# A change to a kernel

A Trainium2 kernel in raw Bass. Each change is traced through the code before it is run; then its result is given, and at the end why.

## The inputs

From the reference program:

~~~python
D_MODEL = 1024
BATCH = 1
SEQ = 1024
DEPTH = 1
N_META = 16
GRID_W = 64
HEAD_DIM = 64
N_Q_HEADS = 8
N_KV_HEADS = 2
GQA_GROUP = N_Q_HEADS // N_KV_HEADS
ATTN_WIDTH = N_Q_HEADS * HEAD_DIM
KV_WIDTH = N_KV_HEADS * HEAD_DIM
FOURIER_GROUPS = 8
FOURIER_GROUP_DIM = 64
FOURIER_WIDTH = FOURIER_GROUPS * FOURIER_GROUP_DIM
MIX_WIDTH = FOURIER_WIDTH + ATTN_WIDTH
IN_WIDTH = 2 * FOURIER_WIDTH + ATTN_WIDTH + 2 * KV_WIDTH + ATTN_WIDTH
SPLIT_POINTS = (FOURIER_WIDTH, 2 * FOURIER_WIDTH, 2 * FOURIER_WIDTH + ATTN_WIDTH,
                2 * FOURIER_WIDTH + ATTN_WIDTH + KV_WIDTH,
                2 * FOURIER_WIDTH + ATTN_WIDTH + 2 * KV_WIDTH)
Q_BLOCK = 128
ROPE_THETA = 10000.0
AXIS_ROT_DIM = HEAD_DIM // 2
AXIS_N_FREQ = AXIS_ROT_DIM // 2
EPS = 1e-6
PLE_DIM = 256
D_MIX = D_MODEL
RET_HEADS = 4
RET_HEAD_DIM = 128
RET_WIDTH = RET_HEADS * RET_HEAD_DIM
RET_CHUNK = 128
MLA_HEADS = 8
MLA_NOPE_DIM = 64
MLA_ROPE_DIM = 32
MLA_V_DIM = 64
MLA_Q_LORA = 384
def setup_inputs(seed=0):
    out = dict(first_inputs(seed))
    for name, value in second_inputs(seed + 1).items():
        if name != "x":
            out[name + "_2"] = value
    return out
def setup_inputs(seed=0):
    import zlib
    import numpy as np
    out = dict(_drawn_inputs(seed))
    spreads = {}
    factors = {'b_fmix': 3.725,
     'q_norm_g': 8.0,
     'k_norm_g': 8.0,
     'mla_q_norm_2': 7.703,
     'mla_kv_norm_2': 5.123,
     'ple_norm_2': 3.581,
     'b_ple_gate_2': 8.0,
     'ret_gn_w_2': 8.0}
    for name, (base, spread) in spreads.items():
        noise = np.random.default_rng([zlib.crc32(name.encode()), seed]).standard_normal(out[name].shape)
        drawn = base * np.exp(spread * noise) if base else spread * noise
        out[name] = __import__('jax').numpy.asarray(drawn.astype(out[name].dtype))
    for name, factor in factors.items():
        out[name] = (out[name] * factor).astype(out[name].dtype)
    return out
~~~

## The kernel

This version passes the check below. Parts that the changes do not touch are left out, as marked.

~~~python
from contextlib import ExitStack
import numpy as np
import concourse.bass as bass
from concourse import mybir
F32 = mybir.dt.float32
F32R = mybir.dt.float32r
BF16 = mybir.dt.bfloat16
I32 = mybir.dt.int32
ALU = mybir.AluOpType
ACT = mybir.ActivationFunctionType
AX = mybir.AxisListType
P = 128
T = 1024
META = 16
L = T + META
# ... lines 16 to 20 left out
NL = L // 2
# ... lines 22 to 29 left out
HALF = 512
# ... lines 31 to 33 left out
    at = len(LOADS)
# ... lines 35 to 56 left out
class Signal:
    def __init__(self, sem, step):
        self.sem, self.step, self.value, self.at, self.counted = sem, step, 0, {}, False
    def up(self, *names):
        self.value += self.step
        for n in names:
            assert not self.counted or self.at[n] == self.value, n
            self.at[n] = self.value
        return self.sem, self.step
    def on(self, name):
        return self.sem, self.at[name] if self.counted else self.at.get(name, self.step)
    def now(self):
        return self.sem, self.value
class Counting:
    def then_inc(self, sem, by):
        return self
    def wait_ge(self, sem, value):
        return self
# ... lines 75 to 78 left out
def two_block_kernel(nc, xT, pT, pos, slabs, cols, squares, rope1, dft, wf, cd, outT):
    with ExitStack() as ctx:
        base = 16512
        top = 207 * 1024
        def at(name, shape, dt, kb):
            size = int(np.prod(shape[1:])) * (2 if dt == BF16 else 4)
            assert int(kb * 1024) + size <= top, (name, kb, size)
            return nc.alloc_sbuf_tensor_at(name, shape, dt, offset=base + int(kb * 1024))
# ... lines 87 to 95 left out
        SQC = at("sqc", [P, 4, P], F32, 24.5)
        TINY = at("tiny", [P, 64], F32, 26.5)
        ONE = at("one", [P, 1], F32, 26.75)
        TOK = at("tok", [P, 56], F32, 26.78125)
        GSQ = at("gsq", [P, KT], F32, 24.4375)
        GG = TINY[:, 48:56]
        XH = at("xh", [P, KT, L], F32R, 27)
        XL = at("xl", [P, KT, L], F32R, 59.5)
# ... lines 104 to 110 stand in the diff
        SIN1 = at("sin1", [P, L], F32, 162.5)
        GT = at("gt", [P, KT, T], F32, 166.75)
        RS = at("rs", [P, L], F32, 199)
        RBM = at("rbm", [P, P], F32, 204)
        GTH = [at(f"gth{j}", [P, T], F32, (199, 162.5)[j]) for j in range(2)]
# ... lines 116 to 123 left out
        GB = at("gb", [P, MT5, 512], F32, 37)
        QSB = at("qsb", [P, NL], F32, 203.5)
        PSB = at("psb", [P, NL], F32, 162.5)
        PTH = [at(f"pth{j}", [P, 8, HALF], F32R, 27 + 32 * j) for j in range(2)]
        PTL = [at(f"ptl{j}", [P, 8, HALF], F32R, 43 + 32 * j) for j in range(2)]
# ... lines 129 to 136 stand in the diff
        SMC = at("smc", [P, 2, 4 * META], F32, 203)
        OT = [at(f"ot{j}", [P, HALF], F32, 162.75 + 2 * j) for j in range(2)]
        MH = at("mh", [P, KT, T], F32R, 27)
        ML = at("ml", [P, KT, T], F32R, 59)
        H = at("h", [P, KT, T], F32, 92)
# ... lines 142 to 175 left out
        LTH = at("lth", [P, 8, HALF], F32R, 108)
        LTL = at("ltl", [P, 8, HALF], F32R, 172)
# ... lines 178 to 181 left out
        MOT = at("mot", [P, HALF], F32, 200)
# ... lines 183 to 185 left out
        SQ4 = at("sq4", [P, 4, HALF], F32, 140)
# ... lines 187 to 197 left out
        PL = at("pl", [P, 2, T], F32R, 148)
# ... lines 199 to 202 left out
        PS = [ctx.enter_context(nc.psum_tensor(f"ps{n}", [P, 2, HALF], F32)) for n in "abcd"]
        A, B, C, Dp = range(4)
        MUL, ADD, SUB, MAX = ALU.mult, ALU.add, ALU.subtract, ALU.max
        psum = signal("psum_written")
        acted = signal("act_written")
        vec = signal("dve_written")
        pooled = signal("pool_written")
# ... lines 210 to 215 left out
        def load(e, name, dst, src):
            e.dma_start(dst, src).then_inc(*landed[name].up("all"))
# ... lines 218 to 232 left out
        def project(e, s, blocks, xh, xl, outs, name, hi=None, lo=None, m=P, used=True):
            j = s % 2
            e.wait_ge(*pooled.on(("split", s)))
            total = 3 * len(blocks)
            n = 0
            for blk, kt in blocks:
                wh, wl = WH[j][:, blk * P:blk * P + m], WL[j][:, blk * P:blk * P + m]
                for pas, (lw, xx) in enumerate(((wh, xh), (wh, xl), (wl, xh))):
                    if pas == 0 and hi is not None:
                        e.wait_ge(*hi(kt))
# ... lines 243 to 249 left out
        def split(e, s):
# ... lines 251 to 254 left out
            e.tensor_tensor(WH[j][:, :], RAW[:, j, :], ONE[:, 0:1].to_broadcast([P, 1024]), MUL
                            ).then_inc(*pooled.up(("high", s)))
            e.wait_ge(*pooled.on(("high", s)))
            e.tensor_tensor(WL[j][:, :], RAW[:, j, :], WH[j][:, :], SUB).then_inc(*pooled.up(("split", s)))
        def token_sums(e, pair, tile, rhs, w, name, meta=False, bank=0, first=True, last=True):
            n = 9 if meta else 8
            for c in range(n):
                rows = P if c < 8 else META
# ... lines 263 to 265 left out
        def token_root(e, pair, n, w, name, meta=False, off=0):
# ... lines 267 to 273 left out
        def token_reciprocal(e, w, name, meta=False, off=0):
# ... lines 275 to 280 left out
        def repeat(e, src, w, rb, name, meta=False):
# ... lines 282 to 287 left out
        def spread(e, pair, rb, name, meta=None):
# ... lines 289 to 293 left out
        def place_all(e, pair, src, name, meta=None):
# ... lines 295 to 330 left out
        def act_norm1(e):
# ... lines 332 to 334 left out
            for kt in range(KT):
                e.wait_ge(*landed[f"x{kt}"].on("all"))
                if kt >= 3:
                    e.wait_ge(*vec.on(("x sum", kt - 2)))
                dst = TMP[4] if kt == 0 else TMP[kt % 2]
                e.activation(dst[:, :], X[:, kt, :], ACT.Square).then_inc(*acted.up(("x sq", kt)))
            e.wait_ge(*landed["cols"].on("all"))
# ... lines 342 to 345 left out
            e.activation(RS[:, 0:T], both(C), ACT.Copy).then_inc(*acted.up("x rs"))
            for m in range(KT):
                e.wait_ge(*vec.on(("x norm", m)))
                e.activation(XH[:, m, :], TMP[2 + m % 2][:, :], ACT.Copy).then_inc(*acted.up(("x high", m)))
        def pe_norm1(e):
            e.wait_ge(*vec.on(("x sum", KT - 1)))
            e.wait_ge(*landed["squares"].on("all"))
# ... lines 353 to 355 left out
        def dve_norm1(e):
            fg = COLS[:, COL["final_g"]:COL["final_g"] + 8]
            e.wait_ge(*landed["cols"].on("all"))
            e.tensor_tensor(GSQ[:, :], fg, fg, MUL)
            e.tensor_tensor(GG, fg, COLS[:, COL["pre_mix"]:COL["pre_mix"] + 8], MUL).then_inc(*vec.up("gains"))
            for kt in range(1, KT):
                e.wait_ge(*acted.on(("x sq", kt)))
                if kt > 1:
                    e.wait_ge(*vec.on(("x sum", kt - 1)))
                e.tensor_tensor(TMP[4][:, :], TMP[4][:, :], TMP[kt % 2][:, :], ADD).then_inc(*vec.up(("x sum", kt)))
# ... lines 366 to 378 left out
        def pool_norm1(e):
            e.memset(ONE[:, :], 1.0).then_inc(*pooled.up("one"))
            e.wait_ge(*pooled.on("one"))
            split(e, 0)
            split(e, 1)
            for m in range(KT):
                if low_on_pool(m):
                    e.wait_ge(*acted.on(("x high", m)))
                    e.tensor_tensor(XL[:, m, :], TMP[2 + m % 2][:, :], XH[:, m, :], SUB
                                    ).then_inc(*pooled.up(("x low", m)))
# ... lines 389 to 391 left out
        def dve_f_in(e):
            x_ready(e)
            e.memset(FT[:, :, L:L + 2], 0.0).then_inc(*vec.up("ft zero"))
# ... lines 395 to 400 left out
        def pe_f_in(e):
            for j in range(4):
# ... lines 403 to 406 left out
                project(e, S_IN1 + j, full, xh, xl, thirds(*((A, C), (B, Dp))[j % 2]), ("f_in", j),
                        hi=lambda kt: acted.on(("x high", kt)), lo=x_low)
        norm_pair = [C, C, Dp, C, Dp]
        def act_head_in(e, j):
            e.wait_ge(*psum.on(("head", j)))
            if j >= 1:
                e.wait_ge(*vec.on(("turned", j - 1)))
# ... lines 414 to 425 left out
        def act_head_norm(e, j):
# ... lines 427 to 432 left out
            repeat(e, TOK[:, 0:18], 2, rsk[:, 0:T], ("head repeat", j), meta=j == 0)
        def pe_head_norm(e, j):
# ... lines 435 to 442 left out
            token_sums(e, pair, sqt, SQC[:, 2, 0:P:HD], 2, ("head sums", j), meta=j == 0)
            e.wait_ge(*acted.on(("head repeat", j)))
            spread(e, pair, rsk[:, 0:T], ("head spread", j), meta=Dp if j == 0 else None)
        def dve_turn(e, j):
            w, g = (L, "k_g") if j == 0 else (T, "q_g")
            e.wait_ge(*acted.on(("head in", j)))
            if j == 0:
                e.wait_ge(*landed["cos1"].on("all"))
                e.wait_ge(*landed["sin1"].on("all"))
# ... lines 452 to 459 left out
            t.then_inc(*vec.up(("turned", j)))
            e.wait_ge(*vec.on(("turned", j)))
            e.tensor_tensor(t1[:, 0:w], t1[:, 0:w], t2[:, 0:w], ADD).then_inc(*vec.up(("sum turned", j)))
        def dve_head_norm(e, j):
            pair, out = norm_pair[j], K1 if j == 0 else Q1[:, j - 1, :]
            e.wait_ge(*acted.on(("head root", j)))
            token_reciprocal(e, 2, ("head rstd", j), meta=j == 0)
            e.wait_ge(*vec.on(("sum turned", j)))
            e.wait_ge(*psum.on(("head spread", j)))
            if j == 0:
                e.tensor_tensor(K1[:, T:L], t1[:, T:L], PS[Dp][:, 0, 0:META], MUL)
                out = K1[:, 0:T]
            e.tensor_tensor(out, t1[:, 0:T], both(pair), MUL).then_inc(*vec.up(("heads", j)))
        def pe_heads(e):
# ... lines 474 to 477 left out
            e.wait_ge(*acted.on("v1"))
# ... lines 479 to 486 left out
                project(e, S_IN1 + 5 + j, full, xh, xl, halves((A, B)[(j - 1) % 2]), ("head", j))
                if j >= 2:
                    pe_head_norm(e, j - 1)
        def act_heads(e):
            act_head_in(e, 0)
# ... lines 492 to 497 stand in the diff
            for j in range(2, 5):
                act_head_norm(e, j - 1)
                act_head_in(e, j)
        def dve_heads(e):
# ... lines 502 to 514 left out
        def act_gate(e, m):
            if m == 0:
                x_ready(e)
            if m == 1:
                e.wait_ge(*vec.on(("turned", 4)))
# ... lines 520 to 523 left out
        def dve_gate(e, m):
            e.wait_ge(*acted.on(("gate", m)))
            e.scalar_tensor_tensor(out=GT[:, m, :], in0=GTH[m % 2][:, :], scalar=1.0, in1=both((A, B)[m % 2]),
                                   op0=ADD, op1=MUL).then_inc(*vec.up(("gate", m)))
        def pe_mixes(e):
            e.wait_ge(*vec.on(("heads", 3)))
            e.wait_ge(*landed["wf"].on("all"))
            e.wait_ge(*landed["cd"].on("all"))
# ... lines 532 to 542 left out
        def dve_fold(e):
            e.wait_ge(*vec.on(("heads", 4)))
            e.tensor_tensor(FE[:, :, 0:NM], FT[:, :, 0:NM], FT[:, :, L:L - NM:-1], ADD)
            e.tensor_tensor(FO[:, :, 0:NM], FT[:, :, 0:NM], FT[:, :, L:L - NM:-1], SUB).then_inc(*vec.up("ft folded"))
# ... lines 547 to 550 left out
            for a in range(2):
                for h in range(2):
                    rows = slice(64 * h, 64 * h + 64)
                    t = e.tensor_copy(WBD[rows, a, :, 64 * h:64 * h + 64],
                                      PS[C][rows, a, :].rearrange("p (j two c) -> p j two c", two=2, c=64)[:, :, h, :])
# ... lines 556 to 566 left out
        def pe_fourier(e):
# ... lines 568 to 577 left out
            e.wait_ge(*landed["ct"].on("all"))
            e.wait_ge(*landed["st"].on("all"))
            for n in range(8):
# ... lines 581 to 583 left out
                c0, cn = h * (NL // 2), NL // 2
                for a, (G_, TB) in enumerate(((GA, CT), (GB, ST))):
                    for mt in range(MT5):
                        w = min(P, NM - mt * P)
                        t = e.matmul(PS[p][:, a, 0:cn], lhsT=G_[0:w, mt, dt * P:dt * P + P],
                                     rhs=TB[0:w, mt, c0:c0 + cn], start=mt == 0, stop=mt == MT5 - 1,
                                     skip_group_check=True)
                t.then_inc(*psum.up(("four", n)))
        def act_fourier(e):
            e.wait_ge(*vec.on(("gate", 7)))
            for mt in range(MT5):
                w = min(P, NM - mt * P)
                e.wait_ge(*psum.on(("mixed", mt)))
                e.activation(GA[0:w, mt, :], PS[four_pair(mt)][0:w, 0, :], ACT.Copy)
                e.activation(GB[0:w, mt, :], PS[four_pair(mt)][0:w, 1, :], ACT.Copy).then_inc(*acted.up(("mixed", mt)))
            for kv in range(2):
                mine, rest = slice(64 * kv, 64 * kv + 64), slice(64 - 64 * kv, 128 - 64 * kv)
                if kv == 0:
                    e.wait_ge(*vec.on(("heads", 0)))
                e.activation(KHH[kv][mine, :], K1[mine, :], ACT.Copy).then_inc(*acted.up(("k high", kv)))
                e.activation(KHH[kv][rest, :], K1[mine, :], ACT.Copy).then_inc(*acted.up(("k both", kv)))
            for n in range(8):
# ... lines 606 to 609 left out
                e.activation(QSB[:, 0:cn], PS[four_pair(MT5 + n)][:, 1, 0:cn], ACT.Copy
                             ).then_inc(*acted.up(("four", n)))
        def dve_fourier(e):
            for kv in range(2):
                mine, rest = slice(64 * kv, 64 * kv + 64), slice(64 - 64 * kv, 128 - 64 * kv)
                e.wait_ge(*acted.on(("k high", kv)))
                e.tensor_tensor(KLL[kv][mine, :], K1[mine, :], KHH[kv][mine, :], SUB)
                e.tensor_tensor(KLL[kv][rest, :], K1[mine, :], KHH[kv][mine, :], SUB).then_inc(*vec.up(("k low", kv)))
            for n in range(8):
                dt, h = divmod(n, 2)
                c0, cn = h * (NL // 2), NL // 2
                p = PS[four_pair(MT5 + n)]
                k0 = META - 1 if h == 0 else 0
                k1 = cn if h == 0 else cn - 1
                e.wait_ge(*acted.on(("four", n)))
                e.scalar_tensor_tensor(out=PSB[:, 0:cn], in0=p[:, 0, 0:cn], scalar=col("b_fmix", dt), in1=QSB[:, 0:cn],
                                       op0=ADD, op1=SUB).then_inc(*vec.up(("four minus", n)))
                r0 = c0 + 1 + k0 - META
                seg = GT[:, dt, r0:r0 + cn - k0]
                e.wait_ge(*vec.on(("four minus", n)))
                e.scalar_tensor_tensor(out=seg, in0=PSB[:, k0:cn], scalar=0.5, in1=seg, op0=MUL, op1=MUL)
                e.scalar_tensor_tensor(out=PSB[:, cn:2 * cn], in0=p[:, 0, 0:cn], scalar=col("b_fmix", dt),
                                       in1=QSB[:, 0:cn], op0=ADD, op1=ADD).then_inc(*vec.up(("four", n)))
                seg = GT[:, dt, T - (c0 + k1):T - (c0 + 1) + 1]
                e.wait_ge(*vec.on(("four", n)))
                e.scalar_tensor_tensor(out=seg, in0=PSB[:, cn + k1 - 1:cn - 1:-1], scalar=0.5, in1=seg,
                                       op0=MUL, op1=MUL).then_inc(*vec.up(("four gated", n)))
        NU, NG = 64, 16
        LAG, AHEAD = 3, 7
        MXM, NB, RSA, RSM, RI = (TINY[:, 4 * n:4 * n + 4] for n in range(1, 6))
# ... lines 640 to 662 stand in the diff
            mine, rest = slice(64 * s, 64 * s + 64), slice(64 - 64 * s, 128 - 64 * s)
            if n >= 2:
                e.wait_ge(*psum.on(("s", 8 * n - 9)))
                e.wait_ge(*psum.on(("meta s", 2 * n - 3)))
            e.tensor_scalar(QST[s][mine, :], Q1[mine, tile, :], 1.0, None, MUL).then_inc(*vec.up(("q high", n)))
            e.wait_ge(*vec.on(("q high", n)))
            e.tensor_tensor(QST[s][rest, :], Q1[mine, tile, :], QST[s][mine, :], SUB).then_inc(*vec.up(("q", n)))
        def pe_meta_scores(e, g):
# ... lines 671 to 677 stand in the diff
                c0 = (4 * (g % 2) + v) * P
                o = PS[Dp][:, 0, v * META:v * META + META]
                e.matmul(o, lhsT=QST[s][:, c0:c0 + P], rhs=KHH[s][:, T:L], start=True, stop=False,
                         skip_group_check=True)
                t = e.matmul(o, lhsT=QST[s][:, c0:c0 + P], rhs=KLL[s][:, T:L], start=False, stop=True,
                             skip_group_check=True)
            t.then_inc(*psum.up(("meta s", g)))
        def pe_scores(e, u):
# ... lines 686 to 691 left out
            for h in range(2):
                c = slice(h * HALF, h * HALF + HALF)
# ... lines 694 to 697 left out
        def pe_turns(e, u):
            e.wait_ge(*pooled.on(("p", u)))
            for h in range(2):
                if u >= 1:
                    e.wait_ge(*vec.on(("p low", u - 1, h)))
                for kt in range(4):
                    c = (4 * h + kt) * P
# ... lines 705 to 728 stand in the diff
        def pe_attention(e):
            pe_values_in(e)
            e.wait_ge(*vec.on("v low"))
            e.wait_ge(*acted.on(("k both", 1)))
            pe_meta_scores(e, 0)
            pe_scores(e, 0)
            for u in range(NU + AHEAD):
                g, phase = divmod(u - AHEAD, 4)
                if g >= 0 and phase == 1:
                    pe_meta_turn(e, g)
                if 0 <= u - LAG < NU:
                    pe_turns(e, u - LAG)
                if u + 1 < NU:
                    pe_scores(e, u + 1)
                if g >= 0 and phase < 3:
                    pe_values(e, g, phase)
                if u % 4 == 1 and u < NU - 4:
                    pe_meta_scores(e, u // 4 + 1)
        def act_exps(e, u):
            v, g = u % 4, u // 4
            e.wait_ge(*vec.on(("bias", u)))
            if u >= 4:
                e.wait_ge(*psum.on(("turned", u - 4, 1)))
# ... lines 752 to 758 stand in the diff
            v, g = u % 4, u // 4
            for h in range(2):
                e.wait_ge(*psum.on(("turned", u, h)))
                if v == 0 and h == 0 and g >= 2:
                    e.wait_ge(*psum.on(("out", g - 2)))
                e.activation(PTH[g % 2][:, 4 * h:4 * h + 4, v * P:v * P + P],
                             PS[C][:, h, :].rearrange("p (k q) -> p k q", q=P), ACT.Copy
                             ).then_inc(*acted.up(("p high", u, h)))
        def act_meta_scores(e, g):
            e.wait_ge(*psum.on(("meta s", g)))
            if g >= 2:
                e.wait_ge(*vec.on(("meta max", g - 2)))
            e.activation(SMC[:, g % 2, :], PS[Dp][:, 0, 0:4 * META], ACT.Copy).then_inc(*acted.up(("meta s", g)))
        def act_attention(e):
            act_values_in(e)
            act_meta_scores(e, 0)
            for u in range(NU + AHEAD):
                g, phase = divmod(u - AHEAD, 4)
                if 0 <= u - LAG < NU:
                    act_parts(e, u - LAG)
                if u < NU:
                    act_exps(e, u)
                if g >= 0 and phase == 1:
# ... lines 782 to 794 stand in the diff
        def dve_meta_max(e, g):
            e.wait_ge(*acted.on(("meta s", g)))
            e.tensor_reduce(MXT[:, 4 * (g % 2):4 * (g % 2) + 4], SMC[:, g % 2, :].rearrange("p (a b) -> p a b", b=META),
                            AX.X, MAX).then_inc(*vec.up(("meta max", g)))
        def dve_maxima(e, u):
            v, g = u % 4, u // 4
            e.wait_ge(*psum.on(("s", u)))
            e.tensor_reduce(MXM[:, v:v + 1], both(u % 2), AX.X, MAX).then_inc(*vec.up(("max", u)))
            e.wait_ge(*vec.on(("max", u)))
            e.tensor_scalar(NB[:, v:v + 1], MXM[:, v:v + 1], MXT[:, 4 * (g % 2) + v:4 * (g % 2) + v + 1], -scale1,
                            MAX, MUL).then_inc(*vec.up(("bias", u)))
# ... lines 806 to 812 stand in the diff
            v, g = u % 4, u // 4
            for h in range(2):
                e.wait_ge(*acted.on(("p high", u, h)))
                e.tensor_tensor(PTL[g % 2][:, 4 * h:4 * h + 4, v * P:v * P + P],
                                PS[C][:, h, :].rearrange("p (k q) -> p k q", q=P),
# ... lines 818 to 832 stand in the diff
            dve_meta_max(e, 0)
            for u in range(NU + AHEAD):
                g, phase = divmod(u - AHEAD, 4)
                if u < NU and u % 16 == 5:
                    dve_stage(e, 2 * (u // 16) + 1)
                if u < NU - 16 and u % 16 == 13:
                    dve_stage(e, 2 * (u // 16) + 2)
                if u < NU:
                    dve_maxima(e, u)
                if 0 <= u - 1 < NU:
# ... lines 843 to 863 stand in the diff
            return ML[:, kt, c:c + n]
        def act_split_half(e, src, h, name):
            for m in range(KT):
                e.activation(half(MH[:, m, :], h), half(src[:, m, :], h), ACT.Copy).then_inc(*acted.up((name, "high", m, h)))
        def dve_split_half(e, src, h, name):
            for m in range(KT):
                e.wait_ge(*acted.on((name, "high", m, h)))
                e.tensor_tensor(half(ML[:, m, :], h), half(src[:, m, :], h), half(MH[:, m, :], h), SUB
# ... lines 872 to 878 left out
        def dve_angles(e, inv, pi, ang, kround, red, name):
            e.tensor_scalar(ang, pi, col(inv), None, MUL).then_inc(*vec.up((name, 0)))
            e.wait_ge(*vec.on((name, 0)))
            e.tensor_scalar(kround, ang, 1.0 / TWO_PI, MAGIC, MUL, ADD).then_inc(*vec.up((name, 1)))
            e.wait_ge(*vec.on((name, 1)))
            e.tensor_scalar(kround, kround, MAGIC, None, SUB).then_inc(*vec.up((name, 2)))
            for n, c in enumerate((C1, C2, C3)):
                e.wait_ge(*vec.on((name, 2 + n)))
                e.scalar_tensor_tensor(out=red, in0=kround, scalar=-c, in1=ang if n == 0 else red, op0=MUL, op1=ADD
# ... lines 888 to 900 left out
        def pe_out1(e):
            for n in range(16):
# ... lines 903 to 905 left out
                project(e, S_OUT1 + n, full, mh, ml, [(quarter(n), h * HALF, HALF)], ("out1", n),
                        hi=lambda kt: acted.on(("mix1", "high", kt, h)), lo=lambda kt: vec.on(("mix1", "low", kt, h)))
# ... lines 908 to 911 left out
            for h in range(2):
                for j, (pair, name) in enumerate(((A, "rk"), (B, "rv"))):
                    e.wait_ge(*vec.on(("h1", 12 + 2 * j + h)))
                    project(e, S_RET + j, full, mh, ml, [(PS[pair][:, h, :], h * HALF, HALF)],
                            (name, 0) if h else (name, "first half"), hi=lambda kt: acted.on(("n2 high", kt, h)),
# ... lines 917 to 922 left out
            e.wait_ge(*vec.on(("acc1", 8 * h + 7)))
            half_sums(e, C, ACC1, h, ("h sums1", h))
            half_sums(e, Dp, ACC2, h, ("h sums2", h))
        def pe_h_spread(e, h):
            e.wait_ge(*vec.on(("r12", h)))
# ... lines 928 to 934 stand in the diff
            act_split_half(e, GT, 0, "mix1")
            act_split_half(e, GT, 1, "mix1")
            for n in range(16):
                h, m = divmod(n, 8)
                e.wait_ge(*vec.on(("h1", n)))
# ... lines 940 to 965 left out
        def act_n2(e, m, h):
            e.wait_ge(*vec.on(("n2", m, h)))
            e.activation(half(MH[:, m, :], h), half(N1[m % 2], h), ACT.Copy).then_inc(*acted.up(("n2 high", m, h)))
        R1, R12 = TOK[:, 0:8], TOK[:, 8:16]
        def n2_low(m, h):
            return (pooled if h == 1 and low_on_pool(m) else vec).on(("n2 low", m, h))
        def dve_out1(e):
            dve_split_half(e, GT, 0, "mix1")
            dve_split_half(e, GT, 1, "mix1")
            for n in range(16):
                h, m = divmod(n, 8)
                e.wait_ge(*psum.on(("out1", n)))
                e.wait_ge(*landed[f"h{m}"].on("all"))
                e.tensor_tensor(half(H[:, m, :], h), half(H[:, m, :], h), quarter(n), ADD).then_inc(*vec.up(("h1", n)))
                if n == 2:
                    e.wait_ge(*landed["pos"].on("all"))
# ... lines 982 to 1002 left out
                else:
                    e.wait_ge(*vec.on(("acc1", n - 1)))
                    e.tensor_tensor(half(ACC1, h), half(ACC1, h), half(RS1, n % 2), ADD)
                    e.scalar_tensor_tensor(out=half(ACC2, h), in0=half(RS1, n % 2), scalar=GSQ[:, m:m + 1],
                                           in1=half(ACC2, h), op0=MUL, op1=ADD).then_inc(*vec.up(("acc1", n)))
# ... lines 1008 to 1016 left out
        def dve_h_roots(e, h):
# ... lines 1018 to 1025 left out
            e.reciprocal(r12, r12).then_inc(*vec.up(("r12 over", h)))
            e.wait_ge(*vec.on(("r12 over", h)))
# ... lines 1028 to 1041 left out
        def pool_out1(e):
            for m in range(KT):
                if low_on_pool(m):
                    e.wait_ge(*acted.on(("n2 high", m, 1)))
                    e.tensor_tensor(half(ML[:, m, :], 1), half(N1[m % 2], 1), half(MH[:, m, :], 1), SUB
                                    ).then_inc(*pooled.up(("n2 low", m, 1)))
# ... lines 1048 to 1055 left out
        def pe_retention(e, h):
# ... lines 1057 to 1071 left out
            t.then_inc(*psum.up(("rk turned", h)))
# ... lines 1073 to 1079 left out
            t.then_inc(*psum.up(("rv turned", h)))
# ... lines 1081 to 1102 left out
        def act_retention(e, h):
# ... lines 1104 to 1108 left out
            e.activation(RRAW[:, :], both(A), ACT.Copy, scale=ret_scale).then_inc(*acted.up(("rk in", h)))
            e.wait_ge(*psum.on(("rv", h)))
            e.activation(RV[:, :], both(B), ACT.Copy).then_inc(*acted.up(("rv in", h)))
            e.wait_ge(*psum.on(("rq", h)))
            e.wait_ge(*vec.on(("rk crossed", h)))
            e.activation(RRAW[:, :], both(A), ACT.Copy).then_inc(*acted.up(("rq in", h)))
            e.wait_ge(*psum.on(("rv turned", h)))
            e.activation(flat(RVN), both(Dp), ACT.Copy).then_inc(*acted.up(("rvn", h)))
            e.wait_ge(*psum.on(("rg", h)))
            if h == 0:
                e.wait_ge(*landed[f"spill{KT - 1}"].on("all"))
# ... lines 1120 to 1122 left out
        def dve_turn2(e, dst, h, name):
# ... lines 1124 to 1128 left out
            e.tensor_tensor(dst[:, :], dst[:, :], RT1[:, :], ADD).then_inc(*vec.up((name, h)))
        def dve_retention(e, h):
# ... lines 1131 to 1138 left out
            e.wait_ge(*psum.on(("rk turned", h)))
# ... lines 1140 to 1144 left out
            if h == 0:
                e.wait_ge(*landed["rx"].on("all"))
# ... lines 1147 to 1161 left out
        def pe_latents(e):
            for n in range(6):
# ... lines 1164 to 1189 left out
                if n == 4:
                    e.wait_ge(*vec.on("q sq sum"))
                    e.wait_ge(*vec.on(("gn mean", 3)))
                    token_sums(e, C, LSQ[0], SQC[:, 1, 0:1], 1, "q sums")
            e.wait_ge(*vec.on("kv sq sum"))
# ... lines 1195 to 1198 left out
            e.wait_ge(*vec.on("kv rstd"))
            place_all(e, Dp, TOK[:, 36:44], "kv spread")
        def act_latents(e):
            e.wait_ge(*vec.on(("ret out", RH - 1)))
            load(e, "pos2", PI2[:, :], pos.broadcast_to((P, T)))
            for n in range(6):
# ... lines 1205 to 1209 left out
                else:
                    e.activation(KRR[:, :], both(p), ACT.Copy).then_inc(*acted.up(("lora", n)))
# ... lines 1212 to 1226 left out
            e.wait_ge(*psum.on("kv sums"))
# ... lines 1228 to 1233 left out
            for j in range(2):
                e.activation(QKS[j][2][64:96, :], KRR[64:96, :], ACT.Copy).then_inc(*acted.up(("kr high", j)))
            e.wait_ge(*vec.on("kr low"))
            load(e, "mask", CMF[:, :, :], squares[4:5].rearrange("n p c -> p n c"))
        def dve_head_mean(e, n):
            e.wait_ge(*psum.on(("gn mean", n)))
            e.tensor_tensor(MX[:, n, :], MX[:, n, :], both(C), SUB).then_inc(*vec.up(("gn mean", n)))
# ... lines 1241 to 1247 left out
        def dve_latents(e):
            mla = [TAB[n][:, :] for n in range(3)]
            for n in range(6):
# ... lines 1251 to 1257 left out
                if n == 2:
                    e.wait_ge(*landed["pos2"].on("all"))
# ... lines 1260 to 1263 left out
                if n == 4:
                    e.wait_ge(*acted.on(("lora", 2)))
                    e.tensor_tensor(LSQ[0][:, :], LSQ[0][:, :], LSQ[1][:, :], ADD).then_inc(*vec.up("q sq two"))
                    e.wait_ge(*vec.on("q sq two"))
                    e.tensor_tensor(LSQ[0][:, :], LSQ[0][:, :], LSQ[2][:, :], ADD).then_inc(*vec.up("q sq sum"))
# ... lines 1269 to 1271 left out
            e.tensor_tensor(LSQ[3][:, :], LSQ[3][:, :], LSQ[4][:, :], ADD).then_inc(*vec.up("kv sq sum"))
            e.wait_ge(*acted.on("kv root"))
# ... lines 1274 to 1291 left out
            e.tensor_tensor(LT[0][64:96, :], KRR[96:128, :], SIN3[96:128, :], MUL).then_inc(*vec.up("kr parts"))
            e.wait_ge(*vec.on("kr parts"))
            e.tensor_tensor(KRR[64:96, :], KRR[64:96, :], LT[0][64:96, :], ADD).then_inc(*vec.up("kr"))
# ... lines 1295 to 1299 left out
            e.wait_ge(*landed["mask"].on("all"))
            e.tensor_copy(CMB[:, 0, :], CMF[:, 0, :])
            e.tensor_copy(CMB[:, 1, :], SQC[:, 0, :]).then_inc(*vec.up("mask"))
# ... lines 1303 to 1338 left out
        def dve_query_turned(e, h):
            e.wait_ge(*vec.on(("q prod", h)))
            e.tensor_tensor(MQ[64:96, :], MQ[64:96, :], MQ[96:128, :], ADD).then_inc(*vec.up(("q turned", h)))
        def act_key_parts(e, h):
# ... lines 1343 to 1345 left out
            e.activation(QKS[h % 2][2][0:64, :], MKV[0:64, :], ACT.Copy).then_inc(*acted.up(("k high2", h)))
# ... lines 1347 to 1350 left out
        def act_query_parts(e, h):
            e.wait_ge(*vec.on(("q turned", h)))
            e.activation(QKS[h % 2][0][0:MQK, :], MQ[0:MQK, :], ACT.Copy).then_inc(*acted.up(("q high2", h)))
# ... lines 1354 to 1367 left out
        def act_mla_values(e, h):
            e.wait_ge(*psum.on(("v2", h)))
            e.activation(VS2[h % 2][:, :, 0:64], v2_turned, ACT.Copy).then_inc(*acted.up(("v2", h)))
        def dve_mla_values(e, h):
            e.wait_ge(*acted.on(("v2", h)))
            e.tensor_tensor(VS2[h % 2][:, :, 64:128], v2_turned, VS2[h % 2][:, :, 0:64], SUB).then_inc(*vec.up(("v2", h)))
# ... lines 1374 to 1452 left out
        def pe_mla_out(e, U):
# ... lines 1454 to 1460 left out
            for kt in range(nk):
                c0 = max(0, kt - 4 * g) * P
# ... lines 1463 to 1466 left out
        def act_mla_out(e, U):
            h = U // 8
            mine, rest = slice(64 * (h % 2), 64 * (h % 2) + 64), slice(64 - 64 * (h % 2), 128 - 64 * (h % 2))
# ... lines 1470 to 1473 left out
        def dve_mla_out(e, U):
            h, g = U // 8, U % 8 // 4
            mine = slice(64 * (h % 2), 64 * (h % 2) + 64)
# ... lines 1477 to 1549 left out
        def pe_out2(e):
            for n in range(16):
# ... lines 1552 to 1556 left out
                project(e, S_OUT2 + n, full, mh, ml, [(quarter(n), h * HALF, HALF)], ("out2", n),
                        hi=lambda kt: acted.on(("mix2", "high", kt, h)), lo=lambda kt: vec.on(("mix2", "low", kt, h)))
# ... lines 1559 to 1696 left out
        def pe_up_first(e):
            for h in range(2):
                for j, (pair, name) in enumerate(((A, "gate2"), (B, "up2"), (C, "gate2"), (Dp, "up2"))):
# ... lines 1700 to 1703 left out
                    project(e, S_FFN + 4 * h + j, full, mh, ml, [(PS[pair][:, h, :], h * HALF, HALF)],
                            (name, 0, j // 2) if h else (name, "first half", j // 2),
                            hi=lambda kt: acted.on(("n3 high", kt, h)), lo=lambda kt: vec.on(("n3 low", kt, h)))
# ... lines 1707 to 1795 left out
        def pe_end(e):
            for m in range(8):
# ... lines 1798 to 1802 left out
                project(e, S_PLEP + m // 4, [(2 * (m % 4), 0), (2 * (m % 4) + 1, 1)],
                        lambda kt, c, n: PH[:, kt, c:c + n], lambda kt, c, n: PL[:, kt, c:c + n], halves(p), ("ple", m),
                        hi=lambda kt: acted.on(("p high", kt)), lo=lambda kt: vec.on(("p low2", kt)), used=m % 4 == 3)
# ... lines 1806 to 1809 left out
            for n in range(16):
# ... lines 1811 to 1817 left out
                project(e, S_PLEG + m, full, lambda kt, c, n: GH[:, kt, c:c + n], lambda kt, c, n: GL[:, kt, c:c + n],
                        [(PS[m % 3][:, h, :], h * HALF, HALF)], ("ple gate", m, h),
                        hi=lambda kt: acted.on(("h3 high", kt, h)), lo=lambda kt: vec.on(("h3 low", kt, h)), used=h == 1)
# ... lines 1821 to 2093 left out
    vec = {"zeta": zeta, "gch": gch, "inv_ret": inv_ret[:, None], "inv_mla": inv_mla[:, None],
           "sgn_ret": half[:, None], "sgn_mla": sgn_mla[:, None], "eps": np.full((P, 1), EPS),
           "halfpi": np.full((P, 1), np.pi / 2)}
    f = np.float32
    return sq.astype(f), rope1.astype(f), dft.astype(f), cd.astype(f), {k: v.astype(f) for k, v in vec.items()}
def slab_layout(w_in, w_out, w_in2, w_uq, w_ukv, w_o, w_gate, w_up, w_down, w_pp, w_pg):
# ... lines 2100 to 2124 left out
    for h in range(MH_):
        q = w_uq[:, h * MQK:h * MQK + MQK]
        q = np.concatenate([q, q[:, 64 + sw]], axis=1)
        kv = w_ukv[:, h * 128:h * 128 + 128]
# ... lines 2129 to 2146 left out
    sq, rope1, dft, cd, vec = shape_constants()
# ... lines 2148 to 2173 left out
~~~

## The check

Each version is built for the chip and then run in the instruction-level simulator with its race detector on. The run must end, and the outputs must be finite and agree with the reference within bounds. A version can fail by a data race, a semaphore race, a deadlock, NaN or inf, wrong values, a read of memory that it has not written, or a refusal by the build. The simulator fills memory that was never written with NaN and refuses most reads of bytes that still belong to an earlier tile.

## Change 1, to the kernel above

~~~diff
--- before.py
+++ after.py
@@ -104,7 +104,7 @@
         X = at("x", [P, KT, L], F32, 92)
         FT = at("ft", [P, 4, 1042], F32, 92)
         K1 = at("k1", [P, L], F32, 112.75)
-        V1 = at("v1", [P, L], F32, 117)
+        V1 = at("v1", [P, L + META], F32, 117)
         Q1 = at("q1", [P, 4, T], F32, 121.25)
         TMP = [at(f"tmp{j}", [P, L], F32, 137.5 + 4.125 * j) for j in range(5)]
         COS1 = at("cos1", [P, L], F32, 158.25)
@@ -129,8 +129,9 @@
         PM = [at(f"pm{j}", [P, 4, META], F32, 91 + 0.25 * j) for j in range(2)]
         KHH = [at(f"khh{j}", [P, L], F32R, 137.5 + 8.25 * j) for j in range(2)]
         KLL = [at(f"kll{j}", [P, L], F32R, 141.625 + 8.25 * j) for j in range(2)]
-        PMH = at("pmh", [META, HALF], F32R, 108.5)
-        PML = at("pml", [META, HALF], F32R, 110.5)
+        PMS = [at(f"pms{j}", [P, 4, 2 * META], F32R, (91.5, 203.5)[j]) for j in range(2)]
+        PMX = [at(f"pmx{j}", [P, 4, 2 * META], F32, (91.5, 203.5)[j]) for j in range(2)]
+        PMT = at("pmt", [2 * META, HALF], F32R, 108.5)
         VS1 = [at(f"vs1{j}", [P, 9, P], F32R, 92 + 4.625 * j) for j in range(2)]
         QST = [at(f"qst{j}", [P, T], F32R, (199, 101.25)[j]) for j in range(2)]
         PB = [at(f"pb{j}", [P, T], F32, (154.75, 158.75, 112.75, 116.75)[j]) for j in range(4)]
@@ -492,6 +493,7 @@
             e.wait_ge(*psum.on("v"))
             for c, n, o in pieces(B, Dp):
                 t = e.activation(V1[:, c:c + n], o, ACT.Copy)
+            t = e.activation(V1[:, L:L + META], o, ACT.Copy)
             t.then_inc(*acted.up("v1"))
             act_head_norm(e, 0)
             act_head_in(e, 1)
@@ -640,23 +642,23 @@
         MXT = TINY[:, 24:32]
         scale1 = HD ** -0.5
         v_both = [PS[C][:, :, :].rearrange("p a (k c) -> p (a k) c", c=P)[:, :, 64 * kv:64 * kv + 64] for kv in range(2)]
-        v_meta = [PS[Dp][0:META, 0, 64 * kv:64 * kv + 64] for kv in range(2)]
+        v_meta = [PS[Dp][0:2 * META, 0, 64 * kv:64 * kv + 64] for kv in range(2)]
         def pe_values_in(e):
             e.wait_ge(*vec.on(("four", 7)))
             for kt in range(8):
                 e.transpose(PS[C][:, kt // 4, (kt % 4) * P:(kt % 4) * P + P], V1[:, kt * P:kt * P + P], SQC[:, 0, :])
-            e.transpose(PS[Dp][0:META, 0, 0:P], V1[:, T:L], SQC[:, 0, :]).then_inc(*psum.up("v turned"))
+            e.transpose(PS[Dp][0:2 * META, 0, 0:P], V1[:, T:L + META], SQC[:, 0, :]).then_inc(*psum.up("v turned"))
         def act_values_in(e):
             e.wait_ge(*psum.on("v turned"))
             e.wait_ge(*vec.on(("four gated", 7)))
             for kv in range(2):
                 e.activation(VS1[kv][:, 0:8, 0:64], v_both[kv], ACT.Copy)
-                e.activation(VS1[kv][0:META, 8, 0:64], v_meta[kv], ACT.Copy).then_inc(*acted.up(("v high", kv)))
+                e.activation(VS1[kv][0:2 * META, 8, 0:64], v_meta[kv], ACT.Copy).then_inc(*acted.up(("v high", kv)))
         def dve_values_in(e):
             e.wait_ge(*acted.on(("v high", 1)))
             for kv in range(2):
                 e.tensor_tensor(VS1[kv][:, 0:8, 64:128], v_both[kv], VS1[kv][:, 0:8, 0:64], SUB)
-                t = e.tensor_tensor(VS1[kv][0:META, 8, 64:128], v_meta[kv], VS1[kv][0:META, 8, 0:64], SUB)
+                t = e.tensor_tensor(VS1[kv][0:2 * META, 8, 64:128], v_meta[kv], VS1[kv][0:2 * META, 8, 0:64], SUB)
             t.then_inc(*vec.up("v low"))
         def dve_stage(e, n):
             tile, s = divmod(n, 2)
@@ -671,7 +673,7 @@
             s = (g // 2) % 2
             e.wait_ge(*vec.on(("q", g // 2)))
             if g >= 3:
-                e.wait_ge(*vec.on(("meta low", g - 3)))
+                e.wait_ge(*acted.on(("meta turned", g - 3)))
             elif g >= 1:
                 e.wait_ge(*acted.on(("meta s", g - 1)))
             for v in range(4):
@@ -705,24 +707,24 @@
                     t = e.transpose(PS[C][:, h, kt * P:kt * P + P], PB[u % 4][:, c:c + P], SQC[:, 0, :])
                 t.then_inc(*psum.up(("turned", u, h)))
         def pe_meta_turn(e, g):
-            e.wait_ge(*pooled.on(("p", 4 * g + 3)))
+            e.wait_ge(*pooled.on(("meta parts", g)))
             e.wait_ge(*acted.on(("meta s", min(g + 2, NG - 1))))
             for x in range(4):
-                t = e.transpose(PS[Dp][0:META, 0, x * P:x * P + P], PM[g % 2][:, x, :], SQC[:, 0, :])
+                t = e.transpose(PS[Dp][0:2 * META, 0, x * P:x * P + P], PMX[g % 2][:, x, :], SQC[:, 0, :])
             t.then_inc(*psum.up(("meta turned", g)))
         def pe_values(e, g, third):
             s = (g // 2) % 2
-            for n in range(6 * third, 6 * third + 6):
+            for n in range(6 * third, min(6 * third + 6, 17)):
                 kt, hl = divmod(n, 2)
-                rows = slice(0, P) if kt < 8 else slice(0, META)
-                rh = (PTH, PTL)[hl][g % 2][:, kt, :] if kt < 8 else (PMH, PML)[hl][:, :]
+                rows = slice(0, P) if kt < 8 else slice(0, 2 * META)
+                rh = (PTH, PTL)[hl][g % 2][:, kt, :] if kt < 8 else PMT[:, :]
                 if n == 0:
                     e.wait_ge(*vec.on(("p low", 4 * g + 3, 1)))
                     if g >= 1:
                         e.wait_ge(*vec.on(("out", g - 1)))
                 if n == 16:
-                    e.wait_ge(*vec.on(("meta low", g)))
-                t = e.matmul(PS[Dp][:, 1, :], lhsT=VS1[s][rows, kt, :], rhs=rh, start=n == 0, stop=n == 17,
+                    e.wait_ge(*acted.on(("meta turned", g)))
+                t = e.matmul(PS[Dp][:, 1, :], lhsT=VS1[s][rows, kt, :], rhs=rh, start=n == 0, stop=n == 16,
                              skip_group_check=True)
             if third == 2:
                 t.then_inc(*psum.up(("out", g)))
@@ -752,7 +754,7 @@
             e.activation(PB[v][:, :], both(u % 2), ACT.Exp, scale=scale1, bias=NB[:, v:v + 1],
                          accum_out=RSA[:, v:v + 1]).then_inc(*acted.up(("exp", u)))
             if v == 0 and g >= 2:
-                e.wait_ge(*psum.on(("meta turned", g - 2)))
+                e.wait_ge(*pooled.on(("meta parts", g - 2)))
             e.activation(PM[g % 2][:, v, :], SMC[:, g % 2, v * META:v * META + META], ACT.Exp, scale=scale1,
                          bias=NB[:, v:v + 1], accum_out=RSM[:, v:v + 1]).then_inc(*acted.up(("exps", u)))
         def act_parts(e, u):
@@ -782,13 +784,13 @@
                     e.wait_ge(*psum.on(("meta turned", g)))
                     if g >= 1:
                         e.wait_ge(*psum.on(("out", g - 1)))
-                    e.activation(PMH[:, :], PS[Dp][0:META, 0, :], ACT.Copy).then_inc(*acted.up(("meta high", g)))
+                    e.activation(PMT[:, :], PS[Dp][0:2 * META, 0, :], ACT.Copy).then_inc(*acted.up(("meta turned", g)))
                 if g >= 0 and phase == 3:
                     s = (g // 2) % 2
                     mine, rest = slice(64 * s, 64 * s + 64), slice(64 - 64 * s, 128 - 64 * s)
                     e.wait_ge(*psum.on(("out", g)))
                     if g >= 2:
-                        e.wait_ge(*vec.on(("gated", g - 2)))
+                        e.wait_ge(*pooled.on(("gated", g - 2)))
                     e.activation(OT[g % 2][mine, :], PS[Dp][rest, 1, :], ACT.Copy).then_inc(*acted.up(("out low", g)))
                 if u % 4 == 1 and u < NU - 4:
                     act_meta_scores(e, u // 4 + 1)
@@ -806,7 +808,8 @@
         def dve_norms(e, u):
             v = u % 4
             e.wait_ge(*acted.on(("exps", u)))
-            e.tensor_tensor(RI[:, v:v + 1], RSA[:, v:v + 1], RSM[:, v:v + 1], ADD).then_inc(*vec.up(("all sum", u)))
+            e.tensor_scalar(RI[:, v:v + 1], RSA[:, v:v + 1], RSM[:, v:v + 1], 2.0, ADD, MUL
+                            ).then_inc(*vec.up(("all sum", u)))
             e.wait_ge(*vec.on(("all sum", u)))
             e.reciprocal(RI[:, v:v + 1], RI[:, v:v + 1]).then_inc(*vec.up(("one over", u)))
         def dve_parts(e, u):
@@ -818,15 +821,11 @@
                                 PTH[g % 2][:, 4 * h:4 * h + 4, v * P:v * P + P], SUB
                                 ).then_inc(*vec.up(("p low", u, h)))
         def dve_outputs(e, g):
-            tile, s, c0 = g // 4, (g // 2) % 2, (g % 2) * HALF
+            s = (g // 2) % 2
             mine = slice(64 * s, 64 * s + 64)
             e.wait_ge(*acted.on(("out low", g)))
             e.tensor_tensor(OT[g % 2][mine, :], OT[g % 2][mine, :], PS[Dp][mine, 1, :], ADD
                             ).then_inc(*vec.up(("out", g)))
-            seg = GT[mine, tile + 4, c0:c0 + HALF]
-            e.wait_ge(*vec.on(("out", g)))
-            e.scalar_tensor_tensor(out=seg, in0=OT[g % 2][mine, :], scalar=0.5, in1=seg, op0=MUL, op1=MUL
-                                   ).then_inc(*vec.up(("gated", g)))
         def dve_attention(e):
             dve_values_in(e)
             dve_stage(e, 0)
@@ -843,21 +842,41 @@
                     dve_norms(e, u - 1)
                 if 0 <= u - LAG < NU:
                     dve_parts(e, u - LAG)
-                if g >= 0 and phase == 1:
-                    e.wait_ge(*acted.on(("meta high", g)))
-                    e.tensor_tensor(PML[:, :], PS[Dp][0:META, 0, :], PMH[:, :], SUB).then_inc(*vec.up(("meta low", g)))
                 if g >= 0 and phase == 3:
                     dve_outputs(e, g)
                 if u % 4 == 1 and u < NU - 4:
                     dve_meta_max(e, u // 4 + 1)
         def pool_attention(e):
             e.wait_ge(*vec.on("v low"))
-            for u in range(NU):
+            for u in range(NU + AHEAD + 1):
                 v, g = u % 4, u // 4
-                e.wait_ge(*vec.on(("one over", u)))
-                e.tensor_tensor(PB[v][:, :], PB[v][:, :], RI[:, v:v + 1].to_broadcast([P, T]), MUL)
-                e.tensor_tensor(PM[g % 2][:, v, :], PM[g % 2][:, v, :], RI[:, v:v + 1].to_broadcast([P, META]), MUL
-                                ).then_inc(*pooled.up(("p", u)))
+                if u < NU:
+                    e.wait_ge(*vec.on(("one over", u)))
+                    e.tensor_tensor(PB[v][:, :], PB[v][:, :], RI[:, v:v + 1].to_broadcast([P, T]), MUL)
+                    e.tensor_tensor(PM[g % 2][:, v, :], PM[g % 2][:, v, :], RI[:, v:v + 1].to_broadcast([P, META]), MUL
+                                    ).then_inc(*pooled.up(("p", u)))
+                if u < NU and v == 3:
+                    pool_meta_parts(e, g)
+                if u >= AHEAD + 4 and (u - AHEAD) % 4 == 0:
+                    pool_gate(e, (u - AHEAD) // 4 - 1)
+        def pool_meta_parts(e, g):
+            if g >= 2:
+                e.wait_ge(*psum.on(("meta turned", g - 2)))
+            e.wait_ge(*pooled.on(("p", 4 * g + 3)))
+            hi = PMS[g % 2][:, :, 0:META]
+            e.tensor_tensor(hi, PM[g % 2][:, :, :], ONE[:, 0:1].unsqueeze(2).to_broadcast([P, 4, META]), MUL
+                            ).then_inc(*pooled.up(("meta high", g)))
+            e.wait_ge(*pooled.on(("meta high", g)))
+            e.tensor_tensor(PMS[g % 2][:, :, META:2 * META], PM[g % 2][:, :, :], hi, SUB
+                            ).then_inc(*pooled.up(("meta parts", g)))
+        def pool_gate(e, g):
+            tile, s, c0 = g // 4, (g // 2) % 2, (g % 2) * HALF
+            mine = slice(64 * s, 64 * s + 64)
+            seg = GT[mine, tile + 4, c0:c0 + HALF]
+            e.wait_ge(*vec.on(("out", g)))
+            e.wait_ge(*pooled.now())
+            e.tensor_tensor(seg, OT[g % 2][mine, :], seg, MUL).then_inc(*pooled.up(("gated", g)))
+            e.wait_ge(*pooled.now())
         def mh(kt, c, n):
             return MH[:, kt, c:c + n]
         def ml(kt, c, n):
@@ -928,7 +947,7 @@
             half_spread(e, Dp, R12, h, ("r12 spread", h))
             half_spread(e, C, R1, h, ("r1 spread", h))
         def act_out1(e):
-            e.wait_ge(*vec.on(("gated", NG - 1)))
+            e.wait_ge(*pooled.on(("gated", NG - 1)))
             for m in range(KT):
                 load(e, f"h{m}", H[:, m, :], xT[m][:, 0:T])
             load(e, "pos", PI[:, :], pos.broadcast_to((P, T)))
~~~

### Trace

1. Hunks in order.
- `V1` grows by 16 columns. `PMH`/`PML` go. `PMS`/`PMX` (F32R and F32 names for the same bytes, 91.5 and 203.5) and `PMT` (32 rows, 108.5) come.
- An extra copy goes to `V1[:, L:L+META]`; the meta transpose, `v_meta` and `VS1[..., 8, :]` become 32 rows.
- `pe_meta_scores` waits on act `meta turned` g-3; `pe_meta_turn` reads `PMX` after pool `meta parts`; `pe_values` runs n to 16.
- Act waits move to `meta parts` g-2 and pool `gated` g-2; the act copy fills `PMT`.
- `dve_norms` doubles the sum; `dve_outputs` loses the gate; the DVE meta low goes.
- Pool gains `pool_meta_parts`, `pool_gate` and 8 more trips; `act_out1` waits on pool.

2. Space. `V1` is 1056*4 = 4224 bytes = 4.125 KiB, so 117 to 121.125; `Q1` starts at 121.25. `PM` ends at 91.5. `PMS[0]` is 4*32*4 = 512 bytes and ends at 92, where `VS1[0]` starts. `SMC` ends at 203.5; `PMS[1]` ends at 204, below the 207 limit. `PTL[1]` ends at 91. `PMT` covers 108.5 to 110.5, between `QST[1]` (ends 105.25) and `PB[2]` (112.75). No overlap among live buffers.

3. Does an older user still hold 203.5? `QSB` is there. Pool first writes `PMS[1]` after `vec.on("v low")`, and DVE reaches that after act `v high`, itself after `("four gated", 7)`. All `QSB` traffic is earlier.

4. The extra V copy: `t = e.activation(V1[:, L:L + META], o, ACT.Copy)` uses the last `o` of `pieces(B, Dp)`. `pieces` is not printed; the meta part is likely a last piece of 16 columns. The increment sits on this last copy, and PE waits on `acted.on("v1")`. The new bytes lie in the old `X` plane kt=7 (120.44 to 124.5), which V1's old tail already reached, so the same ordering covers them.

5. Does 32-row stacking compute the right sum? Transpose input `V1[:, T:L + META]` is [128, 32], output [32, 128]: rows 0..15 and 16..31 both hold meta V. `PMX[:, x, :]` is [128, 32], high then low, giving `PMT` rows high then low. One matmul over 32 rows gives V times (high + low), with V high and low in the output columns, as the two 16-row matmuls did. Third 2 runs n = 12..16; n = 16 gives kt = 8, hl = 0, rows 0..31, `stop` at 16. All rows of `VS1[..., 8, :]` are written by act (0:64) and DVE (64:128).

6. Is every byte of `PMX` written before it is read? Pool writes columns 0:16 and 16:32 under `PMS`, the same address and size; `pe_meta_turn` waits `("meta parts", g)`. The values are already rounded to F32R; transposed as F32 and copied to F32R `PMT`, they stay put. The matmul sees an F32R tensor written by act.

7. Pool operands: SBUF only, all F32/F32R. `PM` is read after `pooled.on(("p", 4*g+3))`, `hi` after `("meta high", g)`, so waits separate the dependent Pool instructions. The broadcast `ONE[:, 0:1].unsqueeze(2).to_broadcast([P, 4, META])` is [P,1,1] widened to [P,4,16], matching the other shapes. The method itself has no printed precedent; that leaves a small residue.

8. Reuse of `PM` and `PMS`. Act writes `PM[g%2]` at v = 0, g >= 2 after `meta parts` g-2, the last reader, since PE no longer reads `PM`. Pool writes `PMS[g%2]` after psum `meta turned` g-2, PE's last read of that slot. Both close.

9. Bank Dp 0. Meta scores G are issued at PE trip 4G-3, after act `meta turned` G-3; the DVE reader is gone, so act alone matters. Middle G = 6: PE trip 21; turn 3 at trip 20; its act copy at act trip 20, ahead of which stands exps 20, needing scores issued at PE trip 19. No cycle. Turn g overwrites scores after act `meta s` min(g+2, 15). At the end, turn 14 (trip 64) could hit act's read of turn 13: `pe_values(13, 2)` at trip 61 waited `acted.on(("meta turned", 13))`. Likewise turn 15 at trip 68 follows the wait at 65. G = 1, 2 come at trips 1 and 5, before turn 0 at trip 8. No collision.

10. `PMT` reuse: act waits `psum.on(("out", g - 1))` before writing. PE reads after act `meta turned` g. Bank Dp 1: `n == 0` waits vec `out` g-1, which follows act's `out low`, so both reads are finished.

11. Pool loop: u = 0..71. Gates at u = 11, 15, ..., 71, giving g = 0..15, all sixteen. Gate g at u = 4g+11 waits vec `out` g from DVE trip 4g+10. That needs parts(4g+7), p(4g+7), earlier on Pool; norms(4g+9) need exps(4g+9), which need turned(4g+5). Before the gate, p(4g+11) needs DVE trip 4g+12, whose parts(4g+9) needs p(4g+9), also earlier. Meta parts g+2 in that trip wait turn g at PE trip 4g+8, which wants meta parts g from Pool trip 4g+3. Act trip 4g+10 waits gated g-2, at Pool trip 4g+3. Last: act trip 70 waits gated 13 at Pool trip 63. No ring found.

12. Gate data. `OT[g%2][mine]` is read after vec `out`; act next writes the slot `OT[g%2]` two groups later, after pool `gated`. `seg` in GT was written by DVE `dve_gate`, earlier in vec's order than `out`. `pooled.now()` is evaluated while Pool's own code is emitted and Pool is the printed incrementer, so it means all earlier Pool work; whether the value resets between the counting and real passes lies in lines left out.

13. The 0.5: `tensor_scalar(..., RSM, 2.0, ADD, MUL)` gives 2(a+m), the reciprocal half of the old; both `PB` and `PM` are scaled, and the gate drops 0.5. Equal. `RI[v]` rewritten at u+4 follows exps(u+4), turned(u,1), p(u).

14. Removed vec `gated`: the printed waits, in act phase 3 and `act_out1`, both moved. After pool `gated` 15 act also has vec `out` 15, hence all earlier DVE gating of tiles 0..3 and psum `out` 15 before the H loads over `VS1`, `PMT` and `PB`. DVE reads GT only after act's `mix1 high`. Waits in lines left out cannot be checked.

15. Weighing: no race, cycle or value fault was found. The riskiest new access is Pool's write of GT and its read of `OT`; `e.wait_ge(*vec.on(("out", g)))` and act's `pooled.on(("gated", g - 2))` close it. Residual risk lies in the `unsqueeze` broadcast and the hidden `pieces`. The version is expected to pass.

Verdict before the run: it passes the check (chance of passing: 86 in 100).

### Result

The version passed the check. It also gave the right result on a Trainium2 chip.

## Why change 1 passed

A near version failed with a data race:

~~~text
RaceCondition: Serialization hazard (Pool instruction with Q7 core 4 reading SBUF partitions 64-79 then Pool instruction with Q7 core 0 reading SBUF partitions 64-79): the earlier instruction is Pool instruction #100 and engine Pool is only synchronized with Pool instructions through #99 when the current instruction issues; two Q7 cores both reading, or both writing, the same 16 SBUF partitions at the same time can corrupt data and hang the Pool engine (seen on trn2 hardware). Make the Pool engine wait for the earlier instruction's completion before it issues the current one.
Earlier instruction:
[cut]
~~~

From that version to this one:

~~~diff
--- before.py
+++ after.py
@@ -875,5 +875,7 @@
             seg = GT[mine, tile + 4, c0:c0 + HALF]
             e.wait_ge(*vec.on(("out", g)))
+            e.wait_ge(*pooled.now())
             e.tensor_tensor(seg, OT[g % 2][mine, :], seg, MUL).then_inc(*pooled.up(("gated", g)))
+            e.wait_ge(*pooled.now())
         def mh(kt, c, n):
             return MH[:, kt, c:c + n]
~~~

The weakest place is `pool_gate`. For s = 1 its operands are `mine` = 64..127. Pool cores count from the operand's start partition, so core 0 reads partitions 64-79 there, while the full-height instructions around it have core 4 on those partitions.

The first gate with s = 1 is g = 2, in Pool trip 19. Just before it stands the `SUB` of `pool_meta_parts` for group 4, and `vec.on(("out", g))` does not depend on that `SUB`. The near version lacks both `pooled.now()` waits. Its message has core 4 and then core 0 reading 64-79, with Pool synchronized only through #99 when #100 is the earlier instruction. The pair is likely this `SUB` as #100 and the gate: the `SUB` itself waits for `("meta high", g)`, which would be #99.

The leading `e.wait_ge(*pooled.now())` closes that pair. The trailing one covers gate to next `PB` scaling, which waits only for `("one over", u)`; omitting it alone was not run. For s = 0 the start is partition 0 and the core map agrees.

The trace in hindsight. The forecast was right, but the decisive risk was not reached. Step 12 reads `pooled.now()` as "all earlier Pool work" and never says why it is needed; step 7 checks only "dependent Pool instructions", while the hazard joins independent ones. Step 15 names the GT and `OT` access and credits `vec` `out` and `gated`; neither orders the gate against its Pool neighbours.

Recounted and holding: `V1` end 121.125, sixteen gates at trips 11 to 71, turns 14 and 15 at trips 64 and 68, the doubled sum. One phrase of step 5 is false: the columns of `VS1` are the columns of `lhsT`, so V high and low land on the output partitions, not in the output columns. This is why act copies `PS[Dp][rest, 1, :]` and DVE adds `PS[Dp][mine, 1, :]`. The sum it argues for is still right.

The pass settles the build doubt about `unsqueeze` in step 7, and the agreement of values supports the guess about `pieces` in step 4. Steps 12 and 14 also rested on lines left out.

To carry over. When work moves to Pool on operands starting at partition 64, check its Pool neighbours on both sides that start at 0: unless each pair is separated by a wait for the earlier one's completion or an explicit drain, two cores can read the same 16 partitions even with no data dependency.
